# A change to a kernel

A Trainium2 kernel in Tile. Each change is traced through the code before it is run; then its result is given, and at the end why.

## The inputs

From the reference program:

~~~python
D_MODEL = 1024
BATCH = 1
SEQ = 1024
DEPTH = 1
ATT_HEADS = 8
ATT_KV_HEADS = 2
ATT_HEAD_DIM = 64
ATT_GROUP = ATT_HEADS // ATT_KV_HEADS
WINDOW = 128
ATT_BLOCK = 128
RET_HEADS = 4
RET_KEY_DIM = 128
RET_VAL_DIM = 256
RET_CHUNK = 128
D_FF = -(-8 * D_MODEL // (3 * 256)) * 256
EPS = 1e-6
ATT_Q_W = ATT_HEADS * ATT_HEAD_DIM
ATT_KV_W = ATT_KV_HEADS * ATT_HEAD_DIM
RET_QK_W = RET_HEADS * RET_KEY_DIM
RET_V_W = RET_HEADS * RET_VAL_DIM
IN_WIDTHS = (ATT_Q_W, ATT_KV_W, ATT_KV_W, RET_QK_W, RET_QK_W, RET_V_W, RET_V_W, D_MODEL, D_MODEL)
D_IN = sum(IN_WIDTHS)
kernel_name = "hybrid_swa_sink_alibi_retention_gated_swiglu"
_drawn_inputs = setup_inputs
def setup_inputs(seed: int = 0) -> dict:
    key = jax.random.key(seed)
    ks = jax.random.split(key, 16)
    f32 = jnp.float32
    def w(k, shape, fan_in):
        return jax.random.normal(k, shape, f32) * (fan_in ** -0.5)
    return {
        "x": jax.random.normal(ks[0], (BATCH, SEQ, D_MODEL), f32),
        "norm_mix": 1.0 + 0.02 * jax.random.normal(ks[1], (DEPTH, D_MODEL), f32),
        "w_in": w(ks[2], (DEPTH, D_MODEL, D_IN), D_MODEL),
        "att_sinks": 0.5 * jax.random.normal(ks[3], (DEPTH, ATT_HEADS), f32),
        "ret_gn_gain": 1.0 + 0.02 * jax.random.normal(ks[4], (DEPTH, RET_V_W), f32),
        "w_att_o": w(ks[5], (DEPTH, ATT_Q_W, D_MODEL), ATT_Q_W),
        "w_ret_o": w(ks[6], (DEPTH, RET_V_W, D_MODEL), RET_V_W),
        "w_out": w(ks[7], (DEPTH, D_MODEL, D_MODEL), D_MODEL),
        "norm_ffn": 1.0 + 0.02 * jax.random.normal(ks[8], (DEPTH, D_MODEL), f32),
        "w_gate": w(ks[9], (DEPTH, D_MODEL, D_FF), D_MODEL),
        "w_up": w(ks[10], (DEPTH, D_MODEL, D_FF), D_MODEL),
        "w_down": w(ks[11], (DEPTH, D_FF, D_MODEL), D_FF),
        "final_norm": 1.0 + 0.02 * jax.random.normal(ks[12], (D_MODEL,), f32),
    }
def setup_inputs(seed=0):
    import zlib
    import numpy as np
    out = dict(_drawn_inputs(seed))
    spreads = {}
    factors = {'norm_mix': 3.416,
     'att_sinks': 35.392,
     'ret_gn_gain': 8.0,
     'norm_ffn': 12.333,
     'final_norm': 8.352}
    for name, (base, spread) in spreads.items():
        noise = np.random.default_rng([zlib.crc32(name.encode()), seed]).standard_normal(out[name].shape)
        drawn = base * np.exp(spread * noise) if base else spread * noise
        out[name] = __import__('jax').numpy.asarray(drawn.astype(out[name].dtype))
    for name, factor in factors.items():
        out[name] = (out[name] * factor).astype(out[name].dtype)
    return out
~~~

## The kernel

This version passes the check below. Parts that the changes do not touch are left out, as marked.

~~~python
from contextlib import ExitStack
import numpy as np
import concourse.bass as bass
import concourse.tile as tile
from concourse import mybir
from concourse.masks import make_identity
from concourse._compat import with_exitstack
F32 = mybir.dt.float32
F32R = mybir.dt.float32r
AF = mybir.ActivationFunctionType
ALU = mybir.AluOpType
P = 128
S = 1024
D = 1024
FF = 2816
KD = D // P
NH = 2
HT = S // NH
NB = S // P
NF = FF // P
EPS = 1e-6
@with_exitstack
def trunk(ctx, tc, xT, gmix, gffn, ggn, gfin, sinks, w_in, w_rv, w_att_o, w_ret_o, w_out,
# ... lines 24 to 26 left out
    U_AK, U_AV, U_AQ, U_GR, U_GA, U_RQ, U_RK, U_RG = 0, 1, 2, 6, 14, 22, 26, 30
    const = ctx.enter_context(tc.tile_pool(name="const", bufs=1))
    sm = ctx.enter_context(tc.tile_pool(name="sm", bufs=3))
    up = ctx.enter_context(tc.tile_pool(name="up", bufs=NSLOT))
    wst = ExitStack()
    wp = wst.enter_context(tc.tile_pool(name="wp", bufs=4))
    dr = ctx.enter_context(tc.tile_pool(name="dr", bufs=1, space=bass.MemoryType.DRAM))
    pj = ctx.enter_context(tc.tile_pool(name="pj", bufs=4, space=bass.MemoryType.PSUM))
    pa = ctx.enter_context(tc.tile_pool(name="pa", bufs=4, space=bass.MemoryType.PSUM))
    def ut(name, dt=F32):
        return up.tile([P, HT], dt, tag="u", name=name)
    def bank(name):
        return pj.tile([P, 512], F32, tag="pj", name=name)
    def abank(name):
        return pa.tile([P, 512], F32, tag="pa", name=name)
    def cload(src, name, pool=None, dt=F32):
        t = (pool or const).tile(list(src.shape), dt, name=name)
        nc.gpsimd.dma_start(t, src)
        return t
    gmix_s = const.tile([P, KD], F32, name="gmix_s")
    nc.scalar.dma_start(gmix_s, gmix)
    ident = const.tile([P, P], F32, name="ident")
    make_identity(nc, ident)
    ones = const.tile([P, 1], F32, name="ones")
    nc.gpsimd.memset(ones, 1.0)
    mhalf = const.tile([P, 4], F32, name="mhalf")
    nc.gpsimd.memset(mhalf, -0.5)
    d_m1 = dr.tile([KD, NH, P, HT], F32, name="d_m1")
    d_gr = dr.tile([KD, NH, P, HT], F32, name="d_gr")
    d_on = dr.tile([KD, NH, P, HT], F32, name="d_on")
    d_x2 = dr.tile([KD, NH, P, HT], F32, name="d_x2")
    d_X = dr.tile([7, NF // 2, P, HT], F32, name="d_X")
    d_M = dr.tile([7, KD // 2, P, HT], F32, name="d_M")
    d_WS = dr.tile([KD // 2, 4, P, KD // 2 * P], F32, name="d_WS")
    d_S = dr.tile([2, KD // 2, P, NF // 2 * P], F32, name="d_S")
    def low(out, raw, hi, eng=None):
        (eng or nc.vector).tensor_tensor(out=out, in0=raw, in1=hi.bitcast(F32), op=ALU.subtract)
    def split(raw, hi, lo, eng=None):
        nc.scalar.copy(out=hi, in_=raw)
        low(lo, raw, hi, eng)
    def wpart(w, a, b=1024, eng=None):
        hi, lo, raw, src = w
        c = slice(a, min(b, src.shape[1]))
        nc.sync.dma_start(raw[:, c], src[:, c])
        split(raw[:, c], hi[:, c], lo[:, c], eng)
    def wload(src, name, defer=False):
        if len(src.shape) == 3:
            src = src.rearrange("p k c -> p (k c)")
        n = src.shape[1]
        raw = wp.tile([P, 1024], F32, tag="raw", name=name + "_r", bufs=2)
        hi = wp.tile([P, 1024], F32R, tag="whi", name=name + "_h")
        lo = wp.tile([P, 1024], F32R, tag="wlo", name=name + "_l")
        w = hi, lo, raw, src
        if not defer:
            wpart(w, 0)
        return w
    def mm3(ps, wh, wl, xh, xl, start, stop):
        nc.tensor.matmul(ps, lhsT=wh, rhs=xh, start=start, stop=False)
        nc.tensor.matmul(ps, lhsT=wh, rhs=xl, start=False, stop=False)
        nc.tensor.matmul(ps, lhsT=wl, rhs=xh, start=False, stop=stop)
    def proj_half(w, X, half, nk, name):
        wh, wl = w[:2]
        ps = bank(name)
        for k in range(nk):
            c = slice(k * P, (k + 1) * P)
            xh, xl = X[k][half]
            mm3(ps, wh[:, c], wl[:, c], xh, xl, k == 0, k == nk - 1)
        return ps
    def gained(src, g, name):
        hi = ut(name + "_h", F32R)
        lo = ut(name + "_l", F32R)
        nc.scalar.activation(hi, src, AF.Copy, scale=g)
        nc.vector.scalar_tensor_tensor(out=lo, in0=src, scalar=g, in1=hi.bitcast(F32), op0=ALU.mult, op1=ALU.subtract)
        return hi, lo
    def square_acc(acc, src, first, name):
        if first:
            nc.scalar.activation(acc, src, AF.Square)
        else:
            sq = ut(name)[:, :src.shape[1]]
            nc.scalar.activation(sq, src, AF.Square)
            nc.gpsimd.tensor_tensor(out=acc, in0=acc, in1=sq, op=ALU.add)
    between = []
    def tick():
        if between:
            between.pop(0)()
    def rstd_mms(accs, n, name, bank=bank):
        pss = bank(name + "_s")
        return pss, [lambda t=t, a=a, acc=acc: nc.tensor.matmul(
            pss[:, t:t + 1], lhsT=acc[:, t * P:(t + 1) * P], rhs=ones, start=a == 0, stop=a == len(accs) - 1,
            skip_group_check=True) for t in range(n // P) for a, acc in enumerate(accs)]
    def rstd_sum(accs, n, name, r=None, bank=bank):
        pss, mms = rstd_mms(accs, n, name, bank)
        for f in mms:
            f()
        return rstd_end(pss, n, name, r)
    def rstd_end(pss, n, name, r=None):
        nb = n // P
        if r is None:
            r = sm.tile([P, 4], F32, tag="rstd", name=name + "_r")[:, :nb]
        nc.vector.tensor_scalar(out=r, in0=pss[:, :nb], scalar1=1.0 / D, scalar2=EPS, op0=ALU.mult, op1=ALU.add)
        nc.gpsimd.tensor_tensor(out=r, in0=r, in1=mhalf[:, :nb], op=ALU.pow)
        return r
    def rstd_bcast(r, n, name, bank=bank):
        nb = n // P
        psb = bank(name + "_b")
        for t in range(nb):
            nc.tensor.matmul(psb[:, t * P:(t + 1) * P], lhsT=r[:, t:t + 1].broadcast_to([P, P]), rhs=ident,
                             start=True, stop=True)
        return psb[:, :n]
    xv = xT.rearrange("(k p) (h c) -> k h p c", p=P, h=NH)
    ov = outT.rearrange("(k p) c -> k p c", p=P)
    wz = const.tile([P, 256], mybir.dt.bfloat16, name="wz")
    nc.vector.memset(wz, 0.0)
    pw = abank("warm")
    for a in range(18):
        nc.tensor.matmul(pw[:, :256], lhsT=wz[:, :P], rhs=wz, start=True, stop=True)
    hT = [[None, None] for _ in range(KD)]
    bc1 = [wp.tile([P, HT], F32, name=f"bc1{a}", bufs=1) for a in range(NH)]
    rn = const.tile([P, NB], F32, name="rn")
# ... lines 146 to 150 left out
    def xload(k, half):
        t = ut(f"x{k}{half}")
        lastx[0] = nc.sync.dma_start(t, xv[k, half])
        xs[k][half] = t
        hT[k][half] = gained(t, gmix_s[:, k:k + 1], f"z{k}{half}")
    def kv_step(ps, w, k, half):
        c = slice(k * P, (k + 1) * P)
        xh, xl = hT[k][half]
        mm3(ps, w[0][:, c], w[1][:, c], xh, xl, k == 0, k == KD - 1)
    W = {}
# ... lines 161 to 163 left out
    for half in range(NH):
        pk_.append(bank(f"ak_p{half}"))
        pv_.append(abank(f"av_p{half}"))
        for k in range(KD):
            xload(k, half)
# ... lines 169 to 178 left out
            else:
                kv_step(pv_[half], wv, k, half)
                if k == 5:
                    rr = [rstd_sum([accs[0]], HT, "rs10", rn[:, 0:4], abank)]
        if half == 0:
            kv_step(pv_[half], wv, KD - 2, half)
# ... lines 185 to 199 left out
    def times_rstd(out, ps, half, scale=None):
        if scale is None:
            nc.vector.tensor_tensor(out=out, in0=ps, in1=bc1[half], op=ALU.mult)
        else:
            nc.vector.scalar_tensor_tensor(out=out, in0=ps, scalar=scale, in1=bc1[half], op0=ALU.mult, op1=ALU.mult)
    SG = {}
    def store(dst, t):
        nc.scalar.dma_start(dst, t)
    def ga_chunk(b, half):
        if half == 0:
            W["ga", b] = wload(w_in[U_GA + b], f"wga{b}")
        pg = proj_half(W["ga", b], hT, half, KD, f"ga_p{b}{half}")
        sg = ut(f"sga{b}{half}")
        times_rstd(sg, pg, half)
        nc.scalar.activation(sg, sg, AF.Sigmoid)
        SG[b, half] = sg
    with tc.tile_pool(name="kp", bufs=1) as kp:
        mask_s = cload(c_mask, "mask_s", kp, mybir.dt.int32)
        mT_s = cload(c_mT, "mT_s", kp)
        KH = [kp.tile([P, S], F32R, name=f"KH{g}") for g in range(2)]
        KL = [kp.tile([P, S], F32R, name=f"KL{g}") for g in range(2)]
        vT = []
        def kv_evac(half):
            hs = slice(half * HT, (half + 1) * HT)
            for g in range(2):
                r = slice(64 * g, 64 * g + 64)
                kd = ut(f"kd{g}{half}")
                ro = slice(64 * (1 - g), 64 * (1 - g) + 64)
                nc.vector.tensor_tensor(out=kd[r], in0=pk_[half][r], in1=bc1[half][r], op=ALU.mult)
                nc.scalar.copy(out=kd[ro], in_=kd[r])
                split(kd, KH[g][:, hs], KL[g][:, hs])
            t = ut(f"avT{half}")
            times_rstd(t, pv_[half], half)
            return t
        def v_prep(t, half):
            ps = abank(f"vn_p{half}")
            for b in range(4):
                nc.tensor.transpose(ps[:, b * P:(b + 1) * P], t[:, b * P:(b + 1) * P], ident)
            vh = ut(f"vh{half}", F32R)
            vl = ut(f"vl{half}", F32R)
            split(ps, vh, vl)
            vT.append((vh, vl))
        Q = {}
        B = {}
        att = [[None, None] for _ in range(4)]
        def q_mm(i, half):
            if half == 0:
                if i > 0:
                    W["q", i] = wload(w_in[U_AQ + i], f"waq{i}")
                B[i] = ut(f"bias{i}")
                nc.sync.dma_start(B[i][:, :256], c_bias[i])
                nc.sync.dma_start(B[i][:, 256:], c_bias0[i])
            return proj_half(W["q", i], hT, half, KD, f"aq_p{i}{half}")
        def q_evac(i, half, ps):
            t = ut(f"q{i}{half}")
            times_rstd(t, ps, half, 0.125)
            q = []
            for g in range(2):
                a = slice(64 * g, 64 * g + 64)
                o = slice(64 * (1 - g), 64 * (1 - g) + 64)
                qq = ut(f"Q{i}{half}{g}", F32R)
                nc.scalar.copy(out=qq[a], in_=t[a])
                low(qq[o], t[a], qq[a])
                q.append(qq)
            Q[i, half] = q
        def q_chunk(i, half):
            q_evac(i, half, q_mm(i, half))
        def spill_chunk(dst, unit, b, half, name):
            if half == 0:
                W[name, b] = wload(w_in[unit + b], f"w{name}{b}")
            ps = proj_half(W[name, b], hT, half, KD, f"{name}_p{b}{half}")
            t = ut(f"{name}{b}{half}")
            times_rstd(t, ps, half)
            store(dst[b, half], t)
        U = {}
        def s1(i, half, n2):
            if n2 == 0:
                U[i, half] = [sm.tile([P, 8], F32, tag=tg, name=f"{tg}{i}{half}") for tg in ("mx", "sums")] + [[]]
# ... lines 278 to 280 left out
            for m in range(2):
                nn = 2 * n2 + m
                n = 4 * half + nn
                ps = abank(f"sc{i}{n}")
                lo = P if n == 0 else 0
                for g in range(2):
                    ks = slice((n - 1) * P + lo, (n + 1) * P)
                    o = ps[:, g * 256 + lo:(g + 1) * 256]
                    lq = q[g][:, nn * P:(nn + 1) * P]
                    nc.tensor.matmul(o, lhsT=lq, rhs=KH[g][:, ks], start=True, stop=False)
                    nc.tensor.matmul(o, lhsT=lq, rhs=KL[g][:, ks], start=False, stop=True)
                pv = ps.rearrange("p (g b j) -> p g b j", g=2, b=2)
                sv = st[:, m * 256:(m + 1) * 256]
                s3 = sv.rearrange("p (g j) -> p g j", g=2)
                nc.scalar.copy(out=s3, in_=pv[:, :, 1, :])
                if n > 0:
                    nc.vector.copy_predicated(s3, mask_s.rearrange("p (g j) -> p g j", g=2), pv[:, :, 0, :])
# ... lines 298 to 306 left out
            nm = sm.tile([P, 4], F32, tag="nm", name=f"nm{i}{half}{n2}")
            es = sm.tile([P, 4], F32, tag="es", name=f"es{i}{half}{n2}")
# ... lines 309 to 324 left out
        PM = {}
        def s2(i, half, n2):
            pt = abank(f"pt{i}{half}{n2}")
            for c in range(4):
                cs = slice(c * P, (c + 1) * P)
# ... lines 330 to 341 left out
        def s3(i, half, n2):
            if n2 == 0:
                att[i][half] = ut(f"ath{i}{half}", F32R), ut(f"atl{i}{half}", F32R)
            ah, al = att[i][half]
            po = abank(f"po{i}{half}{n2}")
            for m in range(2):
                n = 4 * half + 2 * n2 + m
# ... lines 349 to 369 left out
        def fill(n=1):
            for _ in range(n):
                fills.pop(0)()
        def bc_store(half, r):
            nc.scalar.copy(out=bc1[half], in_=rstd_bcast(r, HT, f"rs1{half}", abank))
        bc_store(0, rr[0])
        pq = q_mm(0, 0)
        vt0 = kv_evac(0)
        q_evac(0, 0, pq)
        pq = q_mm(0, 1)
        r = rstd_sum([accs[1]], HT, "rs11", rn[:, 4:8], abank)
        fill()
        bc_store(1, r)
        vt1 = kv_evac(1)
        q_evac(0, 1, pq)
        after.close()
        units = [(i, h, n2) for i in range(4) for h in range(NH) for n2 in range(2)]
        for u in range(len(units) + 2):
            if u < len(units):
                s1(*units[u])
            if u == 0:
                fill()
                v_prep(vt0, 0)
            if u == 2:
                v_prep(vt1, 1)
            if 0 <= u - 1 < len(units):
                fill()
                s2(*units[u - 1])
            if u == 0 or (0 <= u - 2 < len(units)):
                if u % 2 == 0:
                    fill()
            if 0 <= u - 2 < len(units):
                s3(*units[u - 2])
        NGA = 8 - len(fills)
    rp = wst.enter_context(tc.tile_pool(name="rp", bufs=1))
    dt_s = cload(c_dt, "dt_s", rp)
    dq_s = cload(c_dq, "dq_s", rp)
    def weight_sums(m):
        a21, a22, a11, a12 = [ut(f"ws{m}{i}") for i in range(4)]
        for i, t in enumerate((a21, a22, a11, a12)):
            nc.sync.dma_start(t, w_out[m, :, i * 512:(i + 1) * 512])
        for i, (o, a, b) in enumerate(((a22, a21, a22), (a21, a21, a11), (a11, a22, a11), (a12, a11, a12))):
            nc.vector.tensor_tensor(out=o, in0=a, in1=b, op=ALU.add)
            store(d_WS[m, (0, 2, 1, 3)[i]], o)
    wo = None
    for b in range(KD):
        for half in range(NH):
# ... lines 417 to 426 left out
    RT = {}
    KSC = float(np.float32(128.0) ** np.float32(-0.5))
    def rqk_chunk(h, half, which):
        unit = {"q": U_RQ, "k": U_RK}[which] + h
        if half == 0:
            W["r" + which, h] = wload(w_in[unit], f"wr{which}{h}")
        ps = proj_half(W["r" + which, h], hT, half, KD, f"r{which}_p{h}{half}")
        t = ut(f"r{which}{h}{half}")
        times_rstd(t, ps, half, KSC if which == "k" else None)
        RT[which, h, half] = t
# ... lines 437 to 458 left out
    def r4(t):
        return t.rearrange("p (c i) -> p c i", c=4)
    def r1(h, half):
        qT, kT = RT["q", h, half], RT["k", h, half]
        pk = abank(f"pk{h}{half}")
        ps = abank(f"rs{h}{half}")
        for c in range(4):
            cs = slice(c * P, (c + 1) * P)
# ... lines 467 to 481 left out
    def vch(h, c):
        vh, vl = RT["v", h, c // 2]
        cs = slice((c % 2) * 256, (c % 2 + 1) * 256)
        return vh[:, cs], vl[:, cs]
    def r2a(h, half):
        kh, kl = RT["kn", h, half]
        for c2 in range(2):
            pst = abank(f"rst{h}{half}{c2}")
            cs_ = [c for c in (4 * half + 2 * c2, 4 * half + 2 * c2 + 1) if c < NB - 1]
            for c in cs_:
                cs = slice((c % 4) * P, (c % 4 + 1) * P)
                mm3(pst[:, (c % 2) * 256:(c % 2 + 1) * 256], kh[:, cs], kl[:, cs], *vch(h, c), True, True)
            for c in cs_:
                dst = pst[:, (c % 2) * 256:(c % 2 + 1) * 256]
                new = rp.tile([P, 256], F32, tag="state", name=f"state{h}{c}", bufs=2)
# ... lines 497 to 502 left out
                shl = rp.tile([P, 512], F32R, tag="shl", name=f"shl{h}{c}", bufs=5)
                split(new, shl[:, :256], shl[:, 256:])
                RT["sh", h, c + 1] = shl
    def r2b(h, half):
# ... lines 507 to 509 left out
        for c2 in range(2):
            pso = abank(f"ro{h}{half}{c2}")
            y = ut(f"y{h}{half}{c2}")
            mv = sm.tile([P, 2, 2], F32, tag="mv", name=f"mv{h}{half}{c2}")
            for cc in range(2):
# ... lines 515 to 518 left out
                if c > 0:
                    st = RT["sh", h, c]
                    mm3(o, qh[:, cs], ql[:, cs], st[:, :256], st[:, 256:], False, True)
            for cc in range(2):
                o = pso[:, cc * 256:(cc + 1) * 256]
                bst = sm.tile([P, 6], F32, tag="bst", name=f"bst{h}{half}{c2}{cc}")
                nc.vector.bn_stats(out=bst, in_=o)
                nc.vector.bn_aggr(out=mv[:, cc], in_=bst)
            rs = sm.tile([P, 2], F32, tag="rs2", name=f"rs2{h}{half}{c2}")
# ... lines 528 to 535 left out
    def r3(h, half):
        ys = RT["y", h, half]
        for f in range(2):
            pt = abank(f"yt{h}{half}{f}")
            for c in range(4):
                nc.tensor.transpose(pt[:, c * P:(c + 1) * P],
                                    ys[c // 2][:, (c % 2) * 256 + f * P:(c % 2) * 256 + (f + 1) * P], ident)
            t = ut(f"on{h}{f}{half}")
            nc.scalar.activation(t, pt, AF.Copy, scale=ggn_s[:, 2 * h + f:2 * h + f + 1])
            store(d_on[2 * h + f, half], t)
# ... lines 546 to 550 left out
        on = ut(f"onr{b}{half}")
# ... lines 552 to 559 left out
    def proj_chunks(h):
        c = [lambda w=w, hf=hf: rqk_chunk(h, hf, w) for w in ("q", "k") for hf in range(NH)]
        return c + [lambda c2=c2: rv_chunk(h, c2) for c2 in range(4)]
# ... lines 563 to 570 left out
        for half in range(NH):
# ... lines 572 to 585 left out
    hn = [[None, None] for _ in range(KD)]
    bc2 = [ut(f"bc2{half}") for half in range(NH)]
    accs2 = [[], []]
    x2t = [[None, None] for _ in range(KD)]
    QN = ["b11", "b21", "t2", "t3", "t4", "t1", "b22"]
    STAGES = list(zip((1, 2, 6, 7, 4, 5, 3), QN))
    held, now, lowq = [], [0], []
    MG, MW, MT = {}, {}, {}
    def m_load(b, half):
        sg = ut(f"sgr{b}{half}")
        m1 = ut(f"m1r{b}{half}")
        nc.sync.dma_start(sg, d_gr[b, half])
        nc.sync.dma_start(m1, d_m1[b, half])
        MG[b, half] = sg, m1
    def m_gate(b, half):
        nc.scalar.activation(MG[b, half][0], MG[b, half][0], AF.Sigmoid)
    def m_raw(b):
        MW[b] = fraw(w_ret_o[b].rearrange("p k c -> p (k c)"), f"wro{b}_r")
    def m_cut(b):
        MW[b] = [fsplit(MW[b][:, c:c + 512], f"wro{b}{c}") for c in (0, 512)]
    def m_mm(b, half):
        ps = bank(f"ro_p{b}{half}")
        for k in range(KD):
            wh, wl = MW[b][k // 4]
            c = slice(k % 4 * P, (k % 4 + 1) * P)
            xh, xl = ret[k][half]
            mm3(ps, wh[:, c], wl[:, c], xh, xl, k == 0, k == KD - 1)
        MT[b, half] = ps
    def four_sums(get, put, names):
        def one():
            t1, t3 = names(1), get(0, 1)
            nc.vector.tensor_tensor(out=t1, in0=get(0, 0), in1=t3, op=ALU.subtract)
            nc.vector.tensor_tensor(out=t3, in0=t3, in1=get(1, 1), op=ALU.subtract)
            put("t1", t1, 2)
            put("t3", t3, 2)
            return t1
        def two(t1):
            t2, t4 = names(2), get(1, 0)
            nc.vector.tensor_tensor(out=t2, in0=get(1, 1), in1=t1, op=ALU.add)
            nc.vector.tensor_tensor(out=t4, in0=t4, in1=t2, op=ALU.subtract)
            put("t2", t2, 2)
            put("t4", t4, 2)
        return one, two
    def m_keep(j):
        return lambda q, t, d: held.append((now[0] + d - 1, lambda: store(d_M[QN.index(q), j], t)))
    def m_evac(b, half):
        sg, m1 = MG.pop((b, half))
        nc.vector.tensor_tensor(out=sg, in0=MT[b, half], in1=sg, op=ALU.mult)
        nc.vector.tensor_tensor(out=m1, in0=m1, in1=sg, op=ALU.add)
        MT[b, half] = m1
        j = b // 2
        if (b % 2, half) != (0, 1):
            m_keep(j)({(0, 0): "b11", (1, 0): "b21", (1, 1): "b22"}[b % 2, half], m1, 1)
        if b % 2 and half:
            one, two = four_sums(lambda r, c: MT[2 * j + r, c], m_keep(j), lambda i: ut(f"m{i}s{j}"))
            two(one())
    MX = {q: [None] * (KD // 2) for q in QN}
    MR, OW, OB, N2 = {}, {}, {}, {}
    def ox_load(q, j):
        if (q, j) == ("b11", KD // 2 - 1):
            MR[q, j] = MT[KD - 2, 0]
            return
        t = ut(f"mr{q}{j}")
        nc.sync.dma_start(t, d_M[QN.index(q), j])
        MR[q, j] = t
    def ox_hi(q, j):
        hl = ut(f"M{q}{j}h", F32R), ut(f"M{q}{j}l", F32R)
        nc.scalar.copy(out=hl[0], in_=MR[q, j])
        MX[q][j] = hl
    def ox_lo(q, j):
        low(MX[q][j][1], MR.pop((q, j)), MX[q][j][0])
    def ow_raw(k, m):
        c = lambda i: w_out[m, :, i * 512:(i + 1) * 512]
        src = {1: lambda: c(2), 2: lambda: c(3), 4: lambda: c(1), 5: lambda: d_WS[m, 0], 6: lambda: d_WS[m, 1],
               7: lambda: d_WS[m, 2], 3: lambda: d_WS[m, 3]}[k]()
        t = fr.tile([P, 1024], F32, tag="fraw", name=f"or{k}{m}", bufs=4)[:, :512]
        nc.sync.dma_start(t, src)
        OW[k, m] = t
    def ow_cut(k, m):
        OW[k, m] = fsplit(OW[k, m], f"ow{k}{m}")
    def o_mm(k, q, m):
        b = {2: 1, 3: 5}.get(k, k)
        if k not in (2, 3):
            OB[b, m] = (bank if b in (1, 5) else abank)(f"o{b}_{m}")
        product(OB[b, m], OW[k, m], MX[q], k not in (2, 3), True)
    def o_x(b, half):
        t = ut(f"x2{b}{half}")
        nc.sync.dma_start(t, xv[b, half])
        x2t[b][half] = t
    def o_done(b, half, last):
        t = x2t[b][half]
        held.append((now[0] + 1, lambda: store(d_x2[b, half], t)))
        held.append((now[0] + 1, lambda: o_square(b, half, last)))
    def o_square(b, half, last):
        t, acc = x2t[b][half], accs2[half]
        if last or not acc:
            acc.append(ut(f"ssq2{b}{half}"))
            nc.scalar.activation(acc[-1], t, AF.Square)
        else:
            square_acc(acc[0], t, False, f"sq2{b}{half}")
    def o_evac(k, m):
        tt = nc.vector.tensor_tensor
        ps = OB[{2: 1, 3: 5}.get(k, k), m]
        x11, x12, x21, x22 = [x2t[2 * m + r][c] for r in range(2) for c in range(NH)]
        if k == 1:
            N2[m] = ut(f"on{m}")
            nc.scalar.copy(out=N2[m], in_=ps)
        elif k == 2:
            tt(out=x11, in0=ps, in1=x11, op=ALU.add)
            o_done(2 * m, 0, False)
        elif k == 6:
            tt(out=N2[m], in0=ps, in1=N2[m], op=ALU.subtract)
            tt(out=x12, in0=x12, in1=N2[m], op=ALU.subtract)
        elif k == 7:
            tt(out=N2[m], in0=ps, in1=N2[m], op=ALU.add)
            tt(out=x21, in0=x21, in1=N2[m], op=ALU.add)
            tt(out=x22, in0=x22, in1=N2[m], op=ALU.add)
        elif k == 4:
            tt(out=x21, in0=ps, in1=x21, op=ALU.add)
            o_done(2 * m + 1, 0, m > 1)
        elif k == 5:
            tt(out=x22, in0=x22, in1=ps, op=ALU.subtract)
            o_done(2 * m + 1, 1, False)
        else:
            tt(out=x12, in0=ps, in1=x12, op=ALU.add)
            o_done(2 * m, 1, m > 1)
    def normed(b, half):
        t = x2t[b][half]
        nc.vector.scalar_tensor_tensor(out=t, in0=t, scalar=gf_[:, b:b + 1], in1=bc2[half],
                                       op0=ALU.mult, op1=ALU.mult)
        hn[b][half] = t
    def bc2_store(half, r):
        nc.scalar.copy(out=bc2[half], in_=rstd_bcast(r, HT, f"rs2{half}"))
    NJ = KD // 2
    X7 = {q: [None] * NJ for q in ("b11", "b21", "b22", "t1", "t2", "t3", "t4")}
    def xhi(q, j, t):
        hl = ut(f"X{q}{j}h", F32R), ut(f"X{q}{j}l", F32R)
        nc.scalar.copy(out=hl[0], in_=t)
        X7[q][j] = hl
    def xlo(q, j, t):
        low(X7[q][j][1], t, X7[q][j][0])
    fst = ExitStack()
    fr = fw = fx = None
    NFILL, LEAD = 8, 6
    def wt(name):
        return fx.tile([P, HT], F32, tag="wt", name=name, bufs=NWT)
    def fraw(src, name):
        t = fr.tile([P, 1024], F32, tag="fraw", name=name, bufs=4)
        nc.sync.dma_start(t, src)
        return t
    def fsplit(src, name):
        n = src.shape[1]
        hi = fw.tile([P, 512], F32R, tag="fwh", name=name + "_h", bufs=8)[:, :n]
        lo = fw.tile([P, 512], F32R, tag="fwl", name=name + "_l", bufs=8)[:, :n]
        nc.scalar.copy(out=hi, in_=src)
        lowq.append(lambda: low(lo, src, hi))
        return hi, lo
    def lows():
        for f in lowq:
            f()
        lowq.clear()
    def fsum(a, b, name):
        t = fr.tile([P, 512], F32, tag="fsum", name=name, bufs=4)
        nc.vector.tensor_tensor(out=t, in0=a, in1=b, op=ALU.add)
        return t
    E = mybir.EngineType
    manual = ExitStack()
    manual.enter_context(tc.manual_schedule(engines={E.DVE, E.Activation, E.Pool, E.SP}))
    steps, at = [], {}
    def ahead(k, f):
        at.setdefault(max(k, 0), []).append(f)
    def open_pools():
        nonlocal fr, fw, fx
        wst.close()
        fx = fst.enter_context(tc.tile_pool(name="fx", bufs=1, reuse_waits="tile"))
        fr = fst.enter_context(tc.tile_pool(name="fr", bufs=1, reuse_waits="tile"))
        fw = fst.enter_context(tc.tile_pool(name="fw", bufs=1, reuse_waits="tile"))
    NOEVAC = lambda: None
    MW[0] = wload(w_ret_o[0], "wro0")
    MW[0] = [[x[:, c:c + 512] for x in MW[0][:2]] for c in (0, 512)]
    for b in range(KD):
        for half in range(NH):
            k = len(steps)
            ahead(k - 3, lambda b=b, half=half: m_load(b, half))
            ahead(k - 1, lambda b=b, half=half: m_gate(b, half))
            if half == 0 and b > 2:
                ahead(k - 4, lambda b=b: m_raw(b))
                ahead(k - 3, lambda b=b: m_cut(b))
            steps.append([lambda b=b, half=half: m_mm(b, half), lambda b=b, half=half: m_evac(b, half)])
    def first():
        open_pools()
        for b in (1, 2):
            m_raw(b)
        for b in (1, 2):
            m_cut(b)
        lows()
        m_evac(0, 0)
        m_evac(0, 1)
    steps[0][1], steps[1][1] = NOEVAC, first
    NM0 = len(steps)
    for si, (k, q) in enumerate(STAGES):
        for m in range(4):
            t = len(steps)
            r = max(t - LEAD - 2, NM0 - 3 + (t - NM0) // 2)
            ahead(r, lambda a=(k, m): ow_raw(*a))
            ahead(max(t - LEAD, r + 1), lambda a=(k, m): ow_cut(*a))
            if si == 0:
                ahead(NM0 - 3 + m // 3, lambda a=(q, m): ox_load(*a))
                ahead(NM0 - 2 + m // 3, lambda a=(q, m): ox_hi(*a))
                ahead(NM0 - 2 + m // 3, lambda a=(q, m): ox_lo(*a))
            if si + 1 < len(STAGES):
                nq = STAGES[si + 1][1]
                ahead(t - 3, lambda a=(nq, m): ox_load(*a))
                ahead(t - 1, lambda a=(nq, m): ox_hi(*a))
                ahead(t, lambda a=(nq, m): ox_lo(*a))
            for b, half in {2: [(0, 0)], 6: [(0, 1)], 7: [(1, 0), (1, 1)]}.get(k, []):
                ahead(t - 2, lambda b=2 * m + b, half=half: o_x(b, half))
            steps.append((lambda a=(k, q, m): o_mm(*a), lambda a=(k, m): o_evac(*a)))
    NWO = len(steps)
    def product(ps, w, xs, start, stop):
        for j, (xh, xl) in enumerate(xs):
            c = slice(j * P, (j + 1) * P)
            for i, (a, x) in enumerate(((0, xh), (0, xl), (1, xh))):
                nc.tensor.matmul(ps, lhsT=w[a][:, c], rhs=x, start=start and j == 0 and i == 0,
                                 stop=stop and j == len(xs) - 1 and i == 2, skip_group_check=True)
                tick()
    A21, A22 = slice(0, 512), slice(512, 1024)
    A11, A12 = A21, A22
    SIL, AT = {}, {}
    def keep(q, p, t, d):
        held.append((now[0] + d, lambda: store(d_X[QN.index(q), p], t)))
    def again(p):
        t = ut(f"a0{p}")
        nc.sync.dma_start(t, d_X[0, p])
        AT[p, 0, 0] = t
    def token_sums(p, i):
        if i == 0:
            AT[p] = four_sums(lambda r, c: AT[p, r, c], lambda q, t, d: keep(q, p, t, d), lambda i: wt(f"a{i}{p}"))
            AT[p, "t1"] = AT[p][0]()
        else:
            AT[p][1](AT[p, "t1"])
    class Unit:
        def __init__(self, src, name, p, gate):
            self.src, self.name, self.p, self.gate, self.s = src, name, p, gate, {}
        def raw(self, key):
            c = slice(0, 1024) if key[:2] == "ra" else slice(1024, 2048)
            self.s[key] = fraw(self.src[:, c], f"{self.name}_{key}")
        def cut(self, key, src):
            self.s[key] = fsplit(src, f"{self.name}_{key}")
        def add(self, key, a, b):
            self.s[key] = fsum(a, b, f"{self.name}_{key}")
        def done(self, r, c, t):
            if self.gate:
                s = ut(f"fs{self.p}{r}{c}") if (r, c) == (0, 0) else t
                nc.scalar.activation(s, t, AF.Silu)
                SIL[self.p, r, c] = s
            else:
                s = SIL.pop((self.p, r, c))
                nc.vector.tensor_tensor(out=s, in0=t, in1=s, op=ALU.mult)
                AT[self.p, r, c] = s
                if (r, c) == (1, 1) and 2 * self.p < NFILL:
                    held.append((now[0], lambda: again(self.p)))
                if (r, c) != (0, 1):
                    keep({(0, 0): "b11", (1, 1): "b22", (1, 0): "b21"}[r, c], self.p, s, 3)
                else:
                    for i in range(2):
                        held.append((now[0] + 1 + i, lambda i=i: token_sums(self.p, i)))
        def mm(self, k):
            s, n = self.s, self.name
            get = {1: bank, 6: abank, 7: abank, 5: bank, 4: abank}.get(k)
            b = {2: 1, 3: 5}.get(k, k)
            if get:
                s["b", k] = get(f"{n}_{k}")
            w, q = {1: ("a11", "b11"), 2: ("a12", "b21"), 3: ("w4", "b22"), 4: ("a22", "t4"), 5: ("w1", "t1"),
                    6: ("w2", "t2"), 7: ("w3", "t3")}[k]
            product(s["b", b], s[w], X7[q], k not in (2, 3), True)
        def evac(self, k):
            s, n = self.s, self.name
            tt = nc.vector.tensor_tensor
            if k == 1:
                s["p1"] = ut(n + "_p1")
                nc.scalar.copy(out=s["p1"], in_=s["b", 1])
            elif k == 2:
                self.done(0, 0, s["b", 1])
            elif k == 6:
                s["n"] = s["p1"]
                tt(out=s["n"], in0=s["b", 6], in1=s["p1"], op=ALU.subtract)
            elif k == 7:
                s["m"] = wt(n + "_m")
                tt(out=s["m"], in0=s["n"], in1=s["b", 7], op=ALU.add)
            else:
                r, c = {5: (1, 1), 4: (1, 0), 3: (0, 1)}[k]
                t = ut(f"{n}_c{k}")
                if k == 5:
                    tt(out=t, in0=s["m"], in1=s["b", 5], op=ALU.subtract)
                elif k == 4:
                    tt(out=t, in0=s["m"], in1=s["b", 4], op=ALU.add)
                else:
                    tt(out=t, in0=s["b", 5], in1=s["n"], op=ALU.subtract)
                self.done(r, c, t)
        def prep(self, k, rb):
            s = self.s
            if k == 1:
                self.cut("a11", s[rb][:, A11])
            elif k == 2:
                self.cut("a12", s[rb][:, A12])
            elif k == 6:
                self.cut("w2", s["s2"])
            elif k == 7:
                self.cut("w3", s["s3"])
            elif k == 5:
                self.cut("w1", s["s1"])
            elif k == 4:
                self.cut("a22", s["ra"][:, A22])
            else:
                self.cut("w4", s["s4"])
        def sums(self, k, rb):
            s = self.s
            if k == 1:
                self.add("s1", s["ra"][:, A21], s["ra"][:, A22])
            elif k == 2:
                self.add("s2", s["s1"], s[rb][:, A11])
            elif k == 3:
                self.add("s3", s["ra"][:, A21], s[rb][:, A11])
            else:
                self.add("s4", s["s2"], s[rb][:, A12])
    units = [Unit(w[p], f"f{k}{p}", p, k == "g") for p in range(NF // 2) for w, k in ((w_gate, "g"), (w_up, "u"))]
    fsteps = []
    for i in range(NFILL):
        fsteps.append((units[i], 1))
        if i > 0:
            fsteps.append((units[i - 1], 2))
    fsteps.append((units[NFILL - 1], 2))
    for i, u in enumerate(units):
        fsteps += [(u, k) for k in ((6, 7, 5, 4, 3) if i < NFILL else (1, 6, 2, 7, 5, 4, 3))]
    for k, (u, q) in enumerate(fsteps, NWO):
        steps.append((lambda u=u, q=q: u.mm(q), lambda u=u, q=q: u.evac(q)))
        full = u not in units[:NFILL]
        rb = "rb" if full else "rc"
        if q == 1:
            ahead(k - LEAD - 3, lambda u=u: u.raw("rb"))
            if full:
                ahead(k - LEAD - 2, lambda u=u: u.raw("ra"))
                for d, i in ((1, 1), (0, 2), (-1, 3), (-3, 4)):
                    ahead(k - LEAD - d, lambda u=u, i=i: u.sums(i, "rb"))
        if q == 6 and not full:
            ahead(k - LEAD - 4, lambda u=u: u.raw("ra"))
            ahead(k - LEAD - 3, lambda u=u: u.raw("rc"))
            for d, i in ((2, 1), (1, 2), (0, 3), (-2, 4)):
                ahead(k - LEAD - d, lambda u=u, i=i: u.sums(i, "rc"))
        ahead(k - LEAD, lambda u=u, q=q, rb=rb: u.prep(q, "rb" if q in (1, 2) else rb))
    class Items:
        def __init__(self):
            self.l, self.due, self.i = [], [], 0
        def add(self, f):
            self.l.append(f)
        def split(self, q, j, t, d=2):
            n = len(self.l)
            self.due += [(n + d - 1, lambda: xhi(q, j, t())), (n + d + 1, lambda: xlo(q, j, t()))]
        def take(self, n):
            for _ in range(n):
                for f in [f for i, f in self.due if i <= self.i]:
                    f()
                self.due = [(i, f) for i, f in self.due if i > self.i]
                if self.l:
                    self.l.pop(0)()
                self.i += 1
    def tt2(out, name, a, b, op):
        out[0] = ut(name) if name else a()
        nc.vector.tensor_tensor(out=out[0], in0=a(), in1=b(), op=op)
    late0, late1 = Items(), Items()
    for b in range(KD):
        late0.add(lambda b=b: normed(b, 0))
        late0.split("b21" if b % 2 else "b11", b // 2, lambda b=b: hn[b][0])
    T = [[[None] for _ in range(5)] for _ in range(NJ)]
    for j in range(NJ):
# ... lines 962 to 980 left out
    NG, NM = NF // 2, KD // 2
    PIECES = [range(0, 4), range(4, 8), range(8, 11)]
    ND = len(steps)
    XD = {q: [None] * NG for q in QN}
    XR, DW, DB, SB = {}, {}, {}, {}
# ... lines 986 to 988 left out
    def x_load(q, j):
        if (q, j) == ("b11", NG - 1):
            XR[q, j] = AT[j, 0, 0]
            return
        t = ut(f"r{q}{j}")
        nc.sync.dma_start(t, d_X[QN.index(q), j])
        XR[q, j] = t
    def x_hi(q, j):
        hl = ut(f"D{q}{j}h", F32R), ut(f"D{q}{j}l", F32R)
        nc.scalar.copy(out=hl[0], in_=XR[q, j])
        XD[q][j] = hl
    def x_lo(q, j):
        low(XD[q][j][1], XR.pop((q, j)), XD[q][j][0])
    def dw_raw(k, m, pc):
        js = PIECES[pc]
        n = len(js) * P
        c = slice(js[0] * P, js[0] * P + n)
        a = fr.tile([P, 1024], F32, tag="fraw", name=f"dr{k}{m}{pc}", bufs=4)
        src = {1: [W11], 2: [W12], 6: [d_S[0], W11], 7: [W21, W11], 4: [W22], 5: [d_S[0]], 3: [d_S[1], W12]}[k]
        for i, w in enumerate(src):
            nc.sync.dma_start(a[:, i * 512:i * 512 + n], w[m, :, c])
        r = [a[:, i * 512:i * 512 + n] for i in range(len(src))]
        DW[k, m, pc] = r
    def dw_sum(k, m, pc):
        r = DW[k, m, pc]
        c = slice(PIECES[pc][0] * P, (PIECES[pc][-1] + 1) * P)
        for i in range(1, len(r)):
            t = fr.tile([P, 512], F32, tag="fsum", name=f"dt{k}{m}{pc}{i}", bufs=4)[:, :len(PIECES[pc]) * P]
            nc.vector.tensor_tensor(out=t, in0=r[0], in1=r[i], op=ALU.add)
            r[0] = t
            if k == 6:
                held.append((now[0] + 1, lambda t=t: store(d_S[1, m, :, c], t)))
    def s1_raw(m, pc):
        js = PIECES[pc]
        n = len(js) * P
        c = slice(js[0] * P, js[0] * P + n)
        a = fr.tile([P, 1024], F32, tag="fraw", name=f"ds{m}{pc}", bufs=4)
        for i, w in enumerate((W21, W22)):
            nc.sync.dma_start(a[:, i * 512:i * 512 + n], w[m, :, c])
        DW["s1", m, pc] = a, n, c
    def s1_sum(m, pc):
        a, n, c = DW.pop(("s1", m, pc))
        t = a[:, :n]
        nc.vector.tensor_tensor(out=t, in0=a[:, :n], in1=a[:, 512:512 + n], op=ALU.add)
        held.append((now[0] + 1, lambda: store(d_S[0, m, :, c], t)))
    def dw_cut(k, m, pc):
        r = DW.pop((k, m, pc))[0]
        SB[k, m, pc] = fsplit(r, f"dw{k}{m}{pc}")
    def d_mm(k, q, m, pc, cs):
        b = {2: 1, 3: 5}.get(k, k)
        if pc == 0 and k not in (2, 3):
            DB[b, m] = (bank if b in (1, 5) else abank)(f"d{b}_{m}")
        xs_ = [(h[:, cs], l[:, cs]) for h, l in (XD[q][j] for j in PIECES[pc])]
        product(DB[b, m][:, cs], SB[k, m, pc], xs_, pc == 0 and k not in (2, 3), pc == 2)
    def x2load(b, half):
        t = ut(f"y{b}{half}")
        nc.sync.dma_start(t, d_x2[b, half])
        x2[b][half] = t
    N_, acc3 = {}, [None, None]
    def d_square(t, half):
        if acc3[half] is None:
            acc3[half] = ut(f"ssq3{half}")
            square_acc(acc3[half], t, True, "")
        else:
            square_acc(acc3[half], t, False, f"sq3{half}")
    def later_square(t, half):
        held.append((now[0] + 1, lambda: d_square(t, half)))
    def d_evac(k, m, cs):
# ... lines 1057 to 1059 left out
        if k == 1:
            N_[m] = ut(f"dn{m}")
            nc.scalar.copy(out=N_[m], in_=ps)
        elif k == 2:
            tt(out=x11, in0=ps, in1=x11, op=ALU.add)
            later_square(x11, 0)
        elif k == 6:
            tt(out=N_[m], in0=ps, in1=N_[m], op=ALU.subtract)
            tt(out=x12, in0=x12, in1=N_[m], op=ALU.subtract)
        elif k == 7:
            tt(out=N_[m], in0=ps, in1=N_[m], op=ALU.add)
            tt(out=x21, in0=x21, in1=N_[m], op=ALU.add)
            tt(out=x22, in0=x22, in1=N_[m], op=ALU.add)
        elif k == 4:
            tt(out=x21, in0=ps, in1=x21, op=ALU.add)
            later_square(x21, 0)
        elif k == 5:
            tt(out=x22, in0=x22, in1=ps, op=ALU.subtract)
            later_square(x22, 1)
        else:
            tt(out=x12[:, cs], in0=ps[:, cs], in1=x12[:, cs], op=ALU.add)
            if cs == FULL:
                later_square(x12, 1)
            else:
                sq = ut(f"sq3l{m}{cs.start}")[:, :256]
                nc.scalar.activation(sq, x12[:, cs], AF.Square)
                sq3.setdefault(cs.start, []).append(sq)
    FULL, LOW, HIGH = slice(0, HT), slice(0, 256), slice(256, HT)
    sq3 = {}
    for si, (k, q) in enumerate(STAGES):
        runs = [(m, FULL) for m in range(NM)]
        if k == 3:
            runs = [(0, FULL), (1, FULL), (2, LOW), (3, LOW), (2, HIGH), (3, HIGH)]
        for ri, (m, cs) in enumerate(runs):
            for pc in range(3):
                t = len(steps)
                i = 3 * ri + pc
                if cs != HIGH:
                    ahead(t - LEAD - 2, lambda a=(k, m, pc): dw_raw(*a))
                    ahead(t - LEAD - 1, lambda a=(k, m, pc): dw_sum(*a))
                    ahead(t - LEAD, lambda a=(k, m, pc): dw_cut(*a))
                if si + 1 < len(STAGES) and i < NG:
                    nq = STAGES[si + 1][1]
                    ahead(t - 2, lambda a=(nq, i): x_load(*a))
                    ahead(t + 0, lambda a=(nq, i): x_hi(*a))
                    ahead(t + 1, lambda a=(nq, i): x_lo(*a))
                if pc == 0:
                    for b, half in {2: [(0, 0)], 6: [(0, 1)], 7: [(1, 0), (1, 1)]}.get(k, []):
                        ahead(t - 1, lambda b=2 * m + b, half=half: x2load(b, half))
                steps.append((lambda a=(k, q, m, pc, cs): d_mm(*a),
                              (lambda a=(k, m, cs): d_evac(*a)) if pc == 2 else lambda: None))
    for i in range(3 * NM):
        ahead(ND - 60 + 4 * i, lambda a=(i // 3, i % 3): s1_raw(*a))
        ahead(ND - 58 + 4 * i, lambda a=(i // 3, i % 3): s1_sum(*a))
    for j in range(NG):
        ahead(ND - 6 + j // 3, lambda j=j: x_load("b11", j))
        ahead(ND - 5 + j // 3, lambda j=j: x_hi("b11", j))
        ahead(ND - 4 + j // 3, lambda j=j: x_lo("b11", j))
    def finish(psb, half, cs, bs, post=held):
        n = cs.stop - cs.start
        o = ut(f"o{bs[0]}{half}{cs.start}").rearrange("p (b c) -> p b c", c=n)
        for d, b in enumerate(bs):
            nc.vector.scalar_tensor_tensor(out=o[:, d], in0=x2[b][half][:, cs], scalar=gfin_s[:, b:b + 1],
                                           in1=psb, op0=ALU.mult, op1=ALU.mult)
        f = lambda: out_dma(nc.sync, o, half, cs, bs)
        if post is None:
            f()
        else:
            post.append((now[0] + 1, f))
    def out_dma(eng, o, half, cs, bs):
        step = bs[1] - bs[0] if len(bs) > 1 else 1
        c0 = half * HT + cs.start
        eng.dma_start(ov[bs[0]:bs[-1] + 1:step, :, c0:c0 + cs.stop - cs.start].rearrange("b p c -> p b c"), o[:, :len(bs)])
    pre, post = {}, {}
    def stats(k, accs, n, name, use, bank=bank, gap=1):
        box = []
        def q():
            box.append(rstd_mms(accs(), n, name, bank))
            between.extend(box[0][1])
        def e():
            while between:
                tick()
            box.append(rstd_end(box[0][0], n, name))
        pre.setdefault(k, []).append(q)
        post.setdefault(k, []).append(e)
        post.setdefault(k + gap, []).append(lambda: use(box[1]))
    stats(NM0 + 21, lambda: accs2[0], HT, "rs20", lambda r: bc2_store(0, r))
    stats(NWO + 1, lambda: accs2[1], HT, "rs21", lambda r: bc2_store(1, r))
    fin = []
    def fin_half0(r):
        psb = rstd_bcast(r, HT, "rs30", abank)
        fin.extend([lambda b=b: finish(psb, 0, FULL, [b]) for b in range(KD)])
    def fin_low(r):
        psb = rstd_bcast(r, 256, "rs31", abank)
        fin.extend([lambda b=b: finish(psb, 1, LOW, [b, b + 2]) for b in (0, 1, 4, 5)])
    NL = len(steps)
    K4 = ND + 5 * 12
    stats(K4 + 3, lambda: [acc3[0]], HT, "rs30", fin_half0, abank)
    stats(NL - 5, lambda: [acc3[1][:, LOW]] + sq3[0], 256, "rs31", fin_low, abank)
    for k, (mm, evac) in enumerate(steps):
        now[0] = k
        lows()
        for f in at.get(k, []):
            f()
        for f in pre.get(k, []):
            f()
        mm()
        evac()
        for f in post.get(k, []):
            f()
        if k >= NM0 + 22:
            late0.take(3)
        if k >= NWO + 2:
            late1.take(3)
        if fin and (k >= NL - 4 or k % 2):
            fin.pop(0)()
        due = [f for d, f in held if d <= k]
        held[:] = [(d, f) for d, f in held if d > k]
        for f in due:
            f()
    n = 256
    ys = {}
    for b in (3, 5, 7):
        y = ut(f"fy{b}")[:, :n]
        nc.scalar.activation(y, x2[b][1][:, HIGH], AF.Copy, scale=gfin_s[:, b:b + 1])
        ys[b] = y
    nb = n // P
    sqs = [acc3[1][:, HIGH]] + sq3[256]
    pss = [abank(f"rs3l{t}") for t in range(nb)]
    r = sm.tile([P, 4], F32, tag="rstd", name="rs3l_r")[:, :nb]
    for a, acc in enumerate(sqs):
        for t in range(nb):
            nc.tensor.matmul(pss[t][:, :1], lhsT=acc[:, t * P:(t + 1) * P], rhs=ones,
                             start=a == 0, stop=a == len(sqs) - 1)
    for t in range(nb):
        nc.vector.tensor_scalar(out=r[:, t:t + 1], in0=pss[t][:, :1], scalar1=1.0 / D, scalar2=EPS,
                                op0=ALU.mult, op1=ALU.add)
    nc.gpsimd.tensor_tensor(out=r, in0=r, in1=mhalf[:, :nb], op=ALU.pow)
    for f in fin:
        f()
    for _, f in held:
        f()
    psb = rstd_bcast(r, n, "rs3l", abank)
    rb = ut("rb3")[:, :n]
    nc.scalar.copy(out=rb, in_=psb)
    finish(psb, 1, HIGH, [0, 2], None)
    finish(psb, 1, HIGH, [4, 6], None)
    finish(psb, 1, HIGH, [1], None)
    for bs in ([3], [5, 7]):
        o = ut(f"o3l{bs[0]}").rearrange("p (b c) -> p b c", b=2)
        for d, b in enumerate(bs):
            nc.gpsimd.tensor_tensor(out=o[:, d], in0=ys[b], in1=rb, op=ALU.mult)
        out_dma(nc.scalar, o, 1, HIGH, bs)
    manual.close()
    fst.close()
NSLOT = 70
NWT = 4
def _consts():
    i = np.arange(P)[:, None]
    j = np.arange(P)[None, :]
    dist = np.where(j <= i, i - j, i + P - j)
    bias = np.zeros((4, P, 2, P), np.float32)
    bias0 = np.zeros((4, P, 2, P), np.float32)
    for a in range(4):
        for g in range(2):
            slope = 2.0 ** -(4 * g + a + 1)
            bias[a, :, g] = -slope * dist
            bias0[a, :, g] = np.where(j <= i, -slope * dist, -1e30)
    mask = np.broadcast_to((j > i)[:, None, :], (P, 2, P)).astype(np.int32)
    mT = np.stack([(j >= i), (j < i)], 1).astype(np.float32)
    dt = np.zeros((P, 4, P), np.float32)
    dq = np.zeros((P, 4, P), np.float32)
    dk = np.zeros((P, 4), np.float32)
    idx = np.arange(P, dtype=np.float64)
    for h in range(4):
        lg = np.log(1.0 - 2.0 ** (-5.0 - h))
        diff = idx[None, :] - idx[:, None]
        dt[:, h] = np.where(diff >= 0, np.exp(lg * np.maximum(diff, 0.0)), 0.0)
        dq[:, h] = np.exp(lg * (idx + 1.0))[None, :]
        dk[:, h] = np.exp(lg * (P - 1.0 - idx))
    return bias.reshape(4, P, 256), bias0.reshape(4, P, 256), mask.reshape(P, 256), mT, dt, dq, dk
def _units(w, cols):
    k = w.shape[0] // P
    n = w.shape[1] // cols
    return w.reshape(k, P, n, cols).transpose(2, 1, 0, 3)
def _quads(w):
    k, n = w.shape[0] // (2 * P), w.shape[1] // (2 * P)
    q = w.reshape(k, 2, P, n, 2, P).transpose(3, 2, 4, 1, 0, 5)[:, :, ::-1]
    return q.reshape(n, P, 4 * k * P)
def _half_units(w, cols):
    u = _units(w, cols)
    n, _, k, _ = u.shape
    return u.reshape(n, P, 2, k // 2, cols).transpose(0, 2, 1, 3, 4)
def _layout(i):
    f = {k: np.asarray(v) for k, v in i.items()}
    W = f["w_in"][0]
    off = np.cumsum([0, 512, 128, 128, 512, 512, 1024, 1024, 1024, 1024])
    aq, ak, av, rq, rk, rv, rg, ga, gr = [W[:, off[n]:off[n + 1]] for n in range(9)]
# ... lines 1258 to 1278 left out
def kernel(**inputs):
    import concourse.bacc as bacc
    from concourse.bass_utils import run_bass_kernel_spmd
    nc = bacc.Bacc("TRN2", target_bir_lowering=False, num_devices=1)
    arrays, args = {}, []
    for name, a in _layout(inputs).items():
        a = np.ascontiguousarray(a)
        arrays[f"in_{name}_dram"] = a
        args.append(nc.dram_tensor(f"in_{name}_dram", a.shape, mybir.dt.from_np(a.dtype), kind="ExternalInput").ap())
    out = nc.dram_tensor("out_0_dram", (D, S), F32, kind="ExternalOutput").ap()
# ... lines 1289 to 1294 left out
~~~

## The check

Each version is built for the chip and then run in the instruction-level simulator with its race detector on. The run must end, and the outputs must be finite and agree with the reference within bounds. A version can fail by a data race, a semaphore race, a deadlock, NaN or inf, wrong values, a read of memory that it has not written, or a refusal by the build. The simulator fills memory that was never written with NaN and refuses most reads of bytes that still belong to an earlier tile. Tile gives a tile its slot at its first write; tiles of one tag take their slots in the order in which the code first writes them, while other ready work may be reordered; a deadlock over slots is found when the kernel is built. The race detector takes semaphore waits and drains, with what follows from them, as order. Queue order serves between TensorE's matmuls and transposes, except in the row-tile case below; on another engine it does not order a compute instruction's write after an earlier compute instruction's read, whatever the distance. It also counts as data races, when nothing orders them, two engines on one PSUM bank and 32-partition quadrant, reads included; two matmuls from different row tiles of one tiling mode into one bank and quadrant; and two Pool instructions in which different Q7 cores both read or both write the same 16 partitions, the cores being counted from each operand's start partition. A wait on an engine's compute instruction covers its earlier compute instructions. Most reads of SBUF or PSUM bytes last written under another tensor's name are refused, padding included.

## Change 1, to the kernel above

~~~diff
--- before.py
+++ after.py
@@ -702,20 +702,20 @@
             tt(out=x22, in0=x22, in1=N2[m], op=ALU.add)
         elif k == 4:
             tt(out=x21, in0=ps, in1=x21, op=ALU.add)
-            o_done(2 * m + 1, 0, m > 1)
+            o_done(2 * m + 1, 0, False)
         elif k == 5:
             tt(out=x22, in0=x22, in1=ps, op=ALU.subtract)
             o_done(2 * m + 1, 1, False)
         else:
             tt(out=x12, in0=ps, in1=x12, op=ALU.add)
-            o_done(2 * m, 1, m > 1)
+            o_done(2 * m, 1, m == 3)
     def normed(b, half):
         t = x2t[b][half]
         nc.vector.scalar_tensor_tensor(out=t, in0=t, scalar=gf_[:, b:b + 1], in1=bc2[half],
                                        op0=ALU.mult, op1=ALU.mult)
         hn[b][half] = t
     def bc2_store(half, r):
-        nc.scalar.copy(out=bc2[half], in_=rstd_bcast(r, HT, f"rs2{half}"))
+        nc.scalar.copy(out=bc2[half], in_=rstd_bcast(r, HT, f"rs2{half}", abank))
     NJ = KD // 2
     X7 = {q: [None] * NJ for q in ("b11", "b21", "b22", "t1", "t2", "t3", "t4")}
     def xhi(q, j, t):
@@ -863,7 +863,7 @@
             s, n = self.s, self.name
             tt = nc.vector.tensor_tensor
             if k == 1:
-                s["p1"] = ut(n + "_p1")
+                s["p1"] = (wt if self in units[:3] else ut)(n + "_p1")
                 nc.scalar.copy(out=s["p1"], in_=s["b", 1])
             elif k == 2:
                 self.done(0, 0, s["b", 1])
@@ -1143,8 +1143,8 @@
         pre.setdefault(k, []).append(q)
         post.setdefault(k, []).append(e)
         post.setdefault(k + gap, []).append(lambda: use(box[1]))
-    stats(NM0 + 21, lambda: accs2[0], HT, "rs20", lambda r: bc2_store(0, r))
-    stats(NWO + 1, lambda: accs2[1], HT, "rs21", lambda r: bc2_store(1, r))
+    stats(NM0 + 22, lambda: accs2[0], HT, "rs20", lambda r: bc2_store(0, r), abank)
+    stats(NWO + 2, lambda: accs2[1], HT, "rs21", lambda r: bc2_store(1, r), abank)
     fin = []
     def fin_half0(r):
         psb = rstd_bcast(r, HT, "rs30", abank)
@@ -1167,9 +1167,9 @@
         evac()
         for f in post.get(k, []):
             f()
-        if k >= NM0 + 22:
-            late0.take(3)
-        if k >= NWO + 2:
+        if k >= NM0 + 23:
+            late0.take(4)
+        if k >= NWO + 3:
             late1.take(3)
         if fin and (k >= NL - 4 or k % 2):
             fin.pop(0)()
~~~

### Trace

1. Diff, in order.
 - `o_evac` k == 4: `last` becomes False, touching `accs2[0]`, transient `sq2…` tiles and d_x2 stores. k == 3: `last` only for m == 3, touching `accs2[1]`.
 - `bc2_store`: broadcast tile moves from tag "pj" to "pa".
 - `evac` k == 1: `p1` of the first three units moves from tag "u" (70 slots) to tag "wt" (NWT = 4).
 - `stats`: each call one step later, sums on "pa".
 - Takes: late0 starts at NM0 + 23 at rate 4 (was + 22, rate 3); late1 starts at NWO + 3.

2. Step numbers. The `m_mm` loop gives 16 steps, so NM0 = 16. Seven stages of four give NWO = 44. Stage k=2 is 20..23, k=4 is 32..35, k=5 is 36..39, k=3 is 40..43. Then 44 is (u0,1), 45 (u1,1), 46 (u0,2), 47 (u2,1), continuing to 59; 60 is (u0,6).

3. Are all half-0 squares issued before the sum? `o_done` holds `o_square` at `now[0] + 1`, flushed at the end of that step. k=2 squares come at 21..24, and k=4 squares at 33..36. The first finds `not acc` and creates the accumulator; the other seven go through `square_acc`, ScalarE square then Pool add. The list is one tile. The sum's `pre` is at 16 + 22 = 38, after 36. Closed.

4. Half 1: k=5 squares at 37..40, k=3 squares at 41, 42, 43 accumulate, and m == 3 at 44 appends a second tile. (2m+1 and 2m for m = 0..3 are all eight blocks, each once.) `pre` is at 44 + 2 = 46. Nothing is dropped or counted twice.

5. Flags in `rstd_mms`: `start=a == 0, stop=a == len(accs) - 1`, with t outside and a inside. Half 0: four matmuls, each start and stop, on columns 0..3. The Trainium skill's PSUM page says a first matmul clears bits and not data over the bank, so finished columns stay. Half 1: eight matmuls, each column's pair adjacent in this bank; the products between them write other banks. `product` calls `tick()` twelve times, and `e` drains the rest. `rstd_end` reads after all of them. Closed.

6. Positional arguments: `stats(k, accs, n, name, use, bank=bank, gap=1)` receives abank sixth; `rstd_bcast(r, n, name, bank=bank)` receives it fourth. Both fit, and both tiles are [P, 512] F32 in a PSUM pool.

7. Do four "pa" slots suffice? o4_0..3 are written at 32..35 and evacuated in the same steps. At 38 `rs20_s` takes one and is read in the same step; at 39 `rs20_b` takes one and is copied. o5_m are "pj", needing four slots from 36 to 43, now with no statistics tile among them. At 46 and 47 `rs21` uses "pa"; filling steps 44..59 use only bank for k=1, and the next abank use is (u0,6) at 60. No wait closes a circle.

8. Does `normed` read `bc2` before it is written? Half 0: `post[k + gap]` = 39 holds `bc2_store(0)`, and the post list runs before `late0.take(4)`, whose threshold is 39. Half 1: post at 47, threshold 47. In both cases the write precedes the read in code order. The in-place overwrite of `x2t` comes after its squares and d_x2 store (issued by 36 and 44), and Tile orders those reads.

9. Is X7 ready at 44? Item b of late0 is `normed(b, 0)`; xhi is due at index b + 2 and xlo at b + 4. For b = 7 that is 9 and 11, so twelve trips suffice. New trips by the end of 41: 4 × 3 = 12, the same as the old 3 × 4. b11 at 44 and b21 at 46 are ready.

10. Is late1 ready at 60? Thirteen steps, 47..59, give 39 trips, formerly 42. Eight `normed` plus at most five T entries for each of NJ = 4 would be 28 items, with a few trips for trailing splits. The lines filling T are left out, so this count is a bound suggested by `range(5)`, not a proof; a margin of several trips remains, and the later stages need t3, t1, t4, b22 only from 61.

11. Could "wt" run out? DVE, ScalarE, Pool and SP keep code order, so more than four live tiles could deadlock. First trips: p1 of u0, u1, u2 at 44, 45, 47 take three. `s["n"] = s["p1"]` keeps each to its unit's k=3: steps 64, 69, 74. At 61 u0's `m` is the fourth, last read at 63 (k=4). At 64 p1 of u0 goes.

12. Middle: u1 is 65..69, `m` at 66 to 68; live are p1 of u1, p1 of u2 and `m`, three. At 69 u1 is done with (0,1), which holds `token_sums` at 70 and 71. End of 70: `a1`. Step 71: `evac` of u2's k=7 takes `m`. End of 71: `a2`. Live: p1 of u2, `a1`, `m`, `a2`, exactly four.

13. Does anything need a fifth before one goes? `a1` is stored by the hold `now + 2` = 72, `m` is last read at 73, `a2` is stored at 73, p1 of u2 ends at 74. The next `wt` is u3's `m` at 76, since u3's p1 is in "u". Its frees are all issued earlier. Slots come from a pool of free ones, so p1 of u2 outlasting `m` of u0 does no harm. Later units have the old pattern. Closed.

14. `units` inside `evac` is looked up when called; by then it holds Unit objects, not the attention tuples. `wt` is [P, HT] F32 like `ut`, and `fx` opens in `first` at step 1. ScalarE writes p1 before DVE reads it.

15. "u" slots: around 60, X7 has 7 × 4 × 2 = 56 tiles; eight p1 become five. The former extra accumulators (two for half 0, one for half 1) become short `sq` tiles. The one-step delay keeps some `x2t` longer but allocates their hi/lo copies later. Around 39..43 the X7 count at 41 is as before. Pressure falls at the tight place.

16. Weighing: the riskiest access is u2's `m` and `a2` on the fourth "wt" slot at 71; it is closed by `units[:3]`, u1's release at 69 and the stores at 72 and 73. The late1 count rests partly on unprinted lines but has slack. No fault was met; the forecast is a pass.

Verdict before the run: it passes the check (chance of passing: 86 in 100).

### Result

The version passed the check. It also gave the right result on a Trainium2 chip.

## Why change 1 passed

A near version deadlocked:

~~~text
DeadlockException: Deadlock detected!
Tile fg2_rb_7760 (needed by I-7761, InstDMACopy from kernel.py::734) is waiting for a slot of tag 'fraw' of pool 'fr' (bufs=4); all of that tag's slots are held by fg0_rb_7538, fg1_rb_7621, fu0_rb_7568, fu1_rb_7688.
Tile rs20_b_7668 (needed by I-7669, InstMatmult from kernel.py::133) is waiting for a slot of tag 'pj' of pool 'pj' (bufs=4); all of that tag's slots are held by o5_0_7570, o5_1_7596, o5_2_7624, o5_3_7654.
If the tiles on a line above must be live at the same time, raise bufs= for their tag or give some of them another tag.
  line 1289, in kernel: with tile.TileContext(nc) as tc:
~~~

From that version to this one:

~~~diff
--- before.py
+++ after.py
@@ -709,5 +709,5 @@
         else:
             tt(out=x12, in0=ps, in1=x12, op=ALU.add)
-            o_done(2 * m, 1, False)
+            o_done(2 * m, 1, m == 3)
     def normed(b, half):
         t = x2t[b][half]
@@ -716,5 +716,5 @@
         hn[b][half] = t
     def bc2_store(half, r):
-        nc.scalar.copy(out=bc2[half], in_=rstd_bcast(r, HT, f"rs2{half}"))
+        nc.scalar.copy(out=bc2[half], in_=rstd_bcast(r, HT, f"rs2{half}", abank))
     NJ = KD // 2
     X7 = {q: [None] * NJ for q in ("b11", "b21", "b22", "t1", "t2", "t3", "t4")}
@@ -864,5 +864,5 @@
             tt = nc.vector.tensor_tensor
             if k == 1:
-                s["p1"] = ut(n + "_p1")
+                s["p1"] = (wt if self in units[:3] else ut)(n + "_p1")
                 nc.scalar.copy(out=s["p1"], in_=s["b", 1])
             elif k == 2:
@@ -1144,6 +1144,6 @@
         post.setdefault(k, []).append(e)
         post.setdefault(k + gap, []).append(lambda: use(box[1]))
-    stats(NM0 + 22, lambda: accs2[0], HT, "rs20", lambda r: bc2_store(0, r))
-    stats(NWO + 2, lambda: accs2[1], HT, "rs21", lambda r: bc2_store(1, r))
+    stats(NM0 + 22, lambda: accs2[0], HT, "rs20", lambda r: bc2_store(0, r), abank)
+    stats(NWO + 2, lambda: accs2[1], HT, "rs21", lambda r: bc2_store(1, r), abank)
     fin = []
     def fin_half0(r):
@@ -1169,5 +1169,5 @@
             f()
         if k >= NM0 + 23:
-            late0.take(3)
+            late0.take(4)
         if k >= NWO + 3:
             late1.take(3)
~~~

The easiest place to break was tag "pj", with `bufs=4`. Stage k=5 runs at steps 36 to 39, and `o_mm` takes `bank` for b = 5, one slot per m. Stage k=3 accumulates into the same tiles, so `o5_0` is released only by its `o_evac` at step 40. From step 39 all four slots are held.

`bc2_store(0)` runs after the evacuation of step 39. The line that keeps it right is `rstd_bcast(r, HT, f"rs2{half}", abank)`: by then each o4 tile on "pa" has been read in its own step, 32 to 35.

The near version left out `abank`. Its message shows `rs20_b` waiting for "pj" while `o5_0` to `o5_3` hold it. Under the manual order, the ScalarE copy into `bc2[0]` and the DVE `normed` calls at step 39 come before the evacuation at 40, so the release likely waits on the tile that waits for it. The "fraw" line is likely downstream: `fg0_rb` is still needed by the a12 cut at step 40, behind that ScalarE copy.

The deciding rule, four slots and release after the last reader, comes from the code and the message. `rs20_s` at step 38 would still fit beside three o5 tiles; moving only the broadcast was not run.

The trace in hindsight. Step 7 decided it: "needing four slots from 36 to 43, now with no statistics tile among them" is the count the near version fails. Step 16 ranked the "wt" slots as riskiest; the recount there gives exactly four live tiles at step 71, and the pass settles that doubt for the build. Step 10 rested on the left-out lines that fill T, and step 15 formed no full total of the 70 "u" slots; the pass settles both as far as this kernel goes.

To carry over. When a statistics or broadcast tile moves in a hand-ordered schedule, count the PSUM slots of its tag at its new step, including accumulators held open across a later stage. Then check whether their release is queued behind that tile's own reader.
